# A change to a kernel

A Trainium2 kernel in raw Bass for eight cores. Each change is traced through the code before it is run; then its result is given, and at the end why.

## The inputs

From the reference program:

~~~python
D_MODEL = 1024
BATCH = 8
SEQ = 4096
DEPTH = 2
N_EVEN = (DEPTH + 1) // 2
N_ODD = DEPTH // 2
D_A = D_MODEL // 2
CONV_WIDTH = 31
CONV_PAD = CONV_WIDTH // 2
N_POOL = 4
POOL_WINDOWS = (2, 4, 8, 16)
D_B = D_MODEL // 2
G_POOL = D_B // N_POOL
N_FOURIER = 4
D_C = D_MODEL // 2
H_C = D_C // N_FOURIER
N_SGU = 4
D_D = D_MODEL // 2
H_D = D_D // N_SGU
CHUNK = 128
D_IN_EVEN = 2 * D_A + D_B
D_IN_ODD = D_C + 2 * D_D
D_MIX = D_A + D_B
D_FF = ((8 * D_MODEL // 3 + 255) // 256) * 256
EPS = 1e-6
kernel_name = "hybrid_conv_pool_fourier_sgu_encoder"
def setup_inputs(seed: int = 0) -> dict:
    key = jax.random.key(seed)
    ks = jax.random.split(key, 24)
    f32 = jnp.float32
    nrm = lambda k, shape, scale: jax.random.normal(k, shape, f32) * scale
    return {
        'x': jax.random.normal(ks[0], (BATCH, SEQ, D_MODEL), f32),
        'mix_norm_g': 1.0 + nrm(ks[1], (DEPTH, D_MODEL), 0.02),
        'ffn_norm_g': 1.0 + nrm(ks[2], (DEPTH, D_MODEL), 0.02),
        'ev_w_in': nrm(ks[3], (N_EVEN, D_MODEL, D_IN_EVEN), D_MODEL ** -0.5),
        'ev_conv_w': nrm(ks[4], (N_EVEN, CONV_WIDTH, D_A), CONV_WIDTH ** -0.5),
        'ev_conv_b': nrm(ks[5], (N_EVEN, D_A), 0.02),
        'ev_ln_g': 1.0 + nrm(ks[6], (N_EVEN, D_A), 0.02),
        'ev_ln_b': nrm(ks[7], (N_EVEN, D_A), 0.02),
        'ev_pool_w': nrm(ks[8], (N_EVEN, N_POOL, G_POOL, G_POOL), G_POOL ** -0.5),
        'ev_pool_scale': 1.0 + nrm(ks[9], (N_EVEN, N_POOL, G_POOL), 0.02),
        'ev_w_out': nrm(ks[10], (N_EVEN, D_MIX, D_MODEL), D_MIX ** -0.5),
        'od_w_in': nrm(ks[11], (N_ODD, D_MODEL, D_IN_ODD), D_MODEL ** -0.5),
        'od_fourier_w': nrm(ks[12], (N_ODD, N_FOURIER, H_C, H_C), H_C ** -0.5),
        'od_v_ln_g': 1.0 + nrm(ks[13], (N_ODD, N_SGU, H_D), 0.02),
        'od_v_ln_b': nrm(ks[14], (N_ODD, N_SGU, H_D), 0.02),
        'od_spatial_w': nrm(ks[15], (N_ODD, N_SGU, CHUNK, CHUNK), CHUNK ** -0.5),
        'od_spatial_b': 1.0 + nrm(ks[16], (N_ODD, N_SGU, CHUNK), 0.02),
        'od_w_out': nrm(ks[17], (N_ODD, D_MIX, D_MODEL), D_MIX ** -0.5),
        'ffn_w_gate': nrm(ks[18], (DEPTH, D_MODEL, D_FF), D_MODEL ** -0.5),
        'ffn_w_up': nrm(ks[19], (DEPTH, D_MODEL, D_FF), D_MODEL ** -0.5),
        'ffn_w_down': nrm(ks[20], (DEPTH, D_FF, D_MODEL), D_FF ** -0.5),
        'final_norm_g': 1.0 + nrm(ks[21], (D_MODEL,), 0.02),
    }
~~~

## The kernel

This version passes the check below. Parts that the changes do not touch are left out, as marked.

~~~python
import numpy as np
from contextlib import ExitStack
import concourse.bass as bass
import concourse.mybir as mybir
from concourse.bass_utils import run_bass_kernel_spmd
F32 = mybir.dt.float32
BF16 = mybir.dt.bfloat16
AF = mybir.ActivationFunctionType
ALU = mybir.AluOpType
S = 4096
D = 1024
DFF = 2816
NT = S // 128
NJ = DFF // 128
EPS = 1e-6
KB = 1024
NSLOT = 4
# ... lines 18 to 22 left out
    def to(self, *key):
        self.n += self.step
        self.count[key] = self.n
        return self.sem, self.step
    def at(self, *key):
        return self.sem, (self.step if self.known is None else self.known[key])
# ... lines 29 to 33 left out
    def wait_ge(self, *events):
        for sem, n in events:
            if n and self.passed.get(id(sem), 0) < n:
                self.engine.wait_ge(sem, n)
                self.passed[id(sem)] = n
# ... lines 39 to 90 left out
def program(nc, known):
    T = {n: nc.dram_tensor(n, s, F32, kind="ExternalInput").ap() for n, s in IN_SHAPES.items()}
    out = nc.dram_tensor("out", [NT, 128, D], F32, kind="ExternalOutput").ap()
    xres = nc.dram_tensor("xres", [NT, 128, D], F32, kind="Internal").ap()
    xr1 = nc.dram_tensor("xr1", [NT, 128, D], F32, kind="Internal").ap()
# ... lines 96 to 101 stand in the diff
    hdr_ph = hdr.rearrange("(f t) (q p) d -> f p (t q) d", f=2, p=16)
    es = ExitStack()
    signals = {}
# ... lines 105 to 108 left out
    def landing(name, n=None):
        return signal(name, 16) if n is None else [signal("%s%d" % (name, i), 16) for i in range(n)]
    pe, act, dve, pool, sp = [Queue(e) for e in (nc.tensor, nc.scalar, nc.vector, nc.gpsimd, nc.sync)]
    base = (nc.sbuf_base + 31) // 32 * 32
    taken = [0]
    def tile(name, off, shape, dt):
        taken[0] += 1
        size = int(np.prod(shape)) * (2 if dt == BF16 else 4)
        assert base + off + size <= nc.sbuf_usable_end, name
        return nc.alloc_sbuf_tensor_at("%s_%d" % (name, taken[0]), [128] + list(shape), dt, offset=base + int(off),
                                       align_bytes=16)
    ps = es.enter_context(nc.psum_tensor("ps", [128, 8, 512], F32))
    flat = lambda b: ps[:, b:b + 2, :].rearrange("p b n -> p (b n)")
    BIG = tile("BIG", 0, [NT, 8, 128], BF16)
    sm0 = 206 * KB
    sm = sm0 + 608
# ... lines 125 to 138 left out
    hbe = tile("hb", 148 * KB, [3, D], BF16)
# ... lines 140 to 142 left out
    grow = tile("grow", 170 * KB, [D], F32)
    ones32 = tile("ones32", 174 * KB, [128], F32)
    brow = tile("brow", 205 * KB, [512], BF16)
    onesr = tile("onesr", sm + 224, [1], BF16)
    maskf = tile("mask", sm + 240, [8], BF16)
    pwT = tile("pwT", sm + 256, [4, 128], BF16)
# ... lines 149 to 154 left out
    W01 = tile("Wc", 96 * KB, [2, 4, 48, 8], BF16)
    W23 = tile("Wc", 108 * KB, [2, 4, 48, 8], BF16)
    Wc = [W01[:, 0], W01[:, 1], W23[:, 0], W23[:, 1]]
# ... lines 158 to 164 stand in the diff
    wo = [tile("w_out", 152 * KB, [8, D], BF16), tile("w_out", 168 * KB, [8, D], BF16)]
    wgu = [tile("wgu", 168 * KB, [NSLOT, 2, 8, 128], BF16), tile("wgu", 152 * KB, [NSLOT, 2, 8, 128], BF16)]
    xr = tile("xr", 184 * KB, [3, D], F32)
    xp = [tile("xp", 108 * KB, [2, D], F32), tile("xp", 72 * KB, [4, D], F32)]
    hbp = [tile("hbp", 96 * KB, [4, D], BF16), tile("hbp", 88 * KB, [4, D], BF16)]
    hbr = tile("hb", 196 * KB, [2, D], BF16)
    tmp = tile("tmp", 204 * KB, [512], F32)
    gT = tile("gT", 64 * KB, [NJ, 1024], BF16)
    wd = tile("wd", 108 * KB, [NJ, D], BF16)
# ... lines 174 to 181 stand in the diff
    second = {k: [tile("second", o + 7 * KB + 2 * KB * i, [512], F32) for i in range(2)] for k, o in spare.items()}
    fourth = {k: tile("fourth", o + 11 * KB, [512], F32) for k, o in spare.items()}
    h_last = tile("h_last", 166 * KB, [D], BF16)
    w_od = tile("w_in", 160 * KB, [3, 8, 512], BF16)
    hst = tile("hst", 64 * KB, [16, D], BF16)
# ... lines 187 to 205 left out
    bso = tile("bst", sm, [4, 4, 6], F32)
    mvo = tile("mv", sm + 384, [2, 4, 4, 2], F32)
    rso = tile("rs", sm + 640, [2, 4, 4], F32)
    x_ld, x_next, w_ld = landing("x_ld", 8), landing("x_next", 4), landing("w_ld", 6)
    grow_ld, ident_ld, wsh_ld, conv_ld, evec_ld = [landing(n) for n in ("grow_ld", "ident_ld", "wsh_ld", "conv_ld",
                                                                        "evec_ld")]
    pedge_ld, gbc_ld = landing("pedge_ld"), landing("gbc_ld")
# ... lines 213 to 218 stand in the diff
    four_ld, gate_ld, vln_ld, ctm_ld, gcs_ld = [landing(n) for n in ("four_ld", "gate_ld", "vln_ld", "ctm_ld", "gcs_ld")]
    c_st, last_st = landing("c_st", 4), landing("last_st", 2)
    warmed, gain, prod, trp, utp, gv, pqm, cvm, wfm, lnt, opm, gu, dn = [signal(n) for n in (
        "warmed", "gain", "prod", "trp", "utp", "gv", "pqm", "cvm", "wfm", "lnt", "opm", "gu", "dn")]
    cm, um, vm, svm, setm, f1m, fxm, fgm = [signal(n) for n in ("cm", "um", "vm", "svm", "setm", "f1m", "fxm", "fgm")]
    squares, copied, hT_act, uto, gsig, pqo, cvo, wfa, lno, lns, silu = [signal(n) for n in (
        "squares", "copied", "hT_act", "uto", "gsig", "pqo", "cvo", "wfa", "lno", "lns", "silu")]
    co, m3o, ug, vg, f_act = [signal(n) for n in ("co", "m3o", "ug", "vg", "f_act")]
    init, scaled, wsum, hsum, summed, hT_dve, umul, pooled, wgen, gscaled, wfv, bn, aggr, lnm, added, mul = [signal(n) for n in (
        "init", "scaled", "wsum", "hsum", "summed", "hT_dve", "umul", "pooled", "wgen", "gscaled", "wfv", "bn", "aggr", "lnm", "added", "mul")]
    sbr, vst, vag, vno, svo, f_dve = [signal(n) for n in ("sbr", "vst", "vag", "vno", "svo", "f_dve")]
# ... lines 230 to 245 left out
        return b
    def halves(o, i):
# ... lines 248 to 253 stand in the diff
    def quarter(rows_, q):
        return rows_.rearrange("(g p) (q n) -> q p g n", p=32, q=4)[q]
# ... lines 256 to 263 left out
    def h_stage(t):
        return h_last[:] if t == 15 else BIG[:, t + 1].rearrange("p k q -> p (k q)") if t < 15 else hst[:, t - 16]
# ... lines 266 to 278 left out
    def v_row(t):
        if t < 4:
            return vnl[:, t]
        if t < 8:
# ... lines 283 to 289 stand in the diff
        inside = {}
        order = [("op", t, ring[t % len(ring)]) for t in range(8)]
        n = 0
        for c in range(4):
            for kind, t0 in ((("op", 8 * c + 8),) if c < 3 else ()) + (("ff", 8 * c),):
                for t in range(t0, t0 + 8):
                    order.append((kind, t, n % 3))
                    n += 1
        for kind, t, s in order:
            row_slot[l, kind, t] = s
            row_before[l, kind, t] = inside.get(s)
            inside[s] = (kind, t)
    def row(l, kind, t):
        s = row_slot[l, kind, t]
        return xr[:, s] if s < 3 else xp[l][:, s - 3]
    def row_ld(l, kind, t):
        return rows[row_slot[l, kind, t]].at("ld", l, kind, t)
    def row_st(l, kind, t):
        return rows[row_slot[l, kind, t]].at("st", l, kind, t)
# ... lines 309 to 317 left out
    def slices(c):
        if c == 0:
            return [(j, 0) for j in range(4)] + [(j, 1) for j in range(4)] + [(j, h) for j in range(4, NJ) for h in (0, 1)]
        return [(j, h) for j in range(NJ) for h in (0, 1)]
# ... lines 322 to 335 left out
    def tensor_engine():
# ... lines 337 to 394 left out
        def fold(g):
            b = take(2, ("wf", g), wfa.at(g), wfv.at(g))
            pe.wait_ge(wo_ld[2 + g // 2].at(0), pooled.at("weights"))
# ... lines 398 to 400 left out
        def ln_transpose(n):
            t0, t1 = 2 * n, 2 * n + 2
            b = take(2, ("ln", n), lns.at(n))
            pe.wait_ge(lno.at(t1 - 1), ident_ld.at())
            for t in range(t0, t1):
                for c in range(4):
                    last = mm(ps[:, b + t - t0, c * 128:(c + 1) * 128], lhsT=columns(v_row(t), c),
                              rhs=ident[:], start=True, stop=True)
            last.then_inc(*lnt.to(n))
        def out_proj(l, t, part=None):
# ... lines 411 to 414 left out
            for nh in range(2):
                for kk in order if part is None else order[4 * part:4 * part + 4]:
                    pe.wait_ge(wo_ld[kk // 2].at(l))
                    if l == 0 and kk >= 4:
                        pe.wait_ge(wfa.at(kk - 4), wfv.at(kk - 4), pooled.at("done", t // 16))
                    elif l == 0:
                        pe.wait_ge(lns.at(t // 2))
                    elif kk >= 4:
                        pe.wait_ge(svo.at(t))
                    else:
                        pe.wait_ge(f_act.at("g", 3, 7), f_dve.at("g", 3, 6))
                    last = mm(ps[:, b + nh, :], lhsT=BIG[:, t, kk, :], rhs=wo[l][:, kk, nh * 512:(nh + 1) * 512],
                              start=kk == 4, stop=kk == 3)
                last.then_inc(*opm.to(l, t, part, nh))
        def gate_up(l, c, j, h):
            n = c * NJ + j
            t0 = c * 8 + h * 4
            for w in range(2):
                b = take(1, ("gu", l, n, h, w), (mul if w else silu).at(l, n, h))
                pe.wait_ge(wgu_ld[n % NSLOT].at(l, n), *[hT(l, t) for t in range(t0, t0 + 4)])
                for kk in range(8):
                    last = mm(ps[:, b, :], lhsT=wgu[l][:, n % NSLOT, w, kk, :], rhs=BIG[:, t0:t0 + 4, kk, :],
                              start=kk == 0, stop=kk == 7)
# ... lines 438 to 443 stand in the diff
        def product(l, c, j, name):
            n, t0 = c * NJ + j, c * 8
            w, s = {"P1": (0, None), "P2": (1, None), "P3": (2, 3), "P4": (4, None), "P5": (3, 0), "P6": (6, 1),
                    "P7": (5, 2)}[name]
            if name == "P1":
                bank(j % 2, ("Y", l, n), mul.at(l, n, 0))
                pe.wait_ge(wsl_ld[n % 3].at(l, n), *[hT(l, t) for t in range(t0, t0 + 8)])
                pe.wait_ge(hsum.at(l, c, 3))
            elif name == "P2":
                bank(4, ("X", l, n), summed.at(l, n, "gate 0"))
            elif name == "P7":
                bank(2 + j % 2, ("Z", l, n), summed.at(l, n, "gate 1"))
            elif name == "P6":
                pe.wait_ge(copied.at(l, n, "P1"))
            elif name == "P5":
                pe.wait_ge(copied.at(l, n, "P1 + P6"))
            elif name == "P3":
# ... lines 461 to 469 left out
            last.then_inc(*prod.to(l, n, name))
        def sevenths(l, c):
            for j in range(NJ):
# ... lines 473 to 479 left out
                if j:
                    product(l, c, j - 1, "P4")
# ... lines 482 to 486 left out
            down(l, c, 0, {10: "P3", 16: "P4"})
        def down(l, c, i, beside={}):
# ... lines 489 to 492 left out
            for nh in range(2):
                for j in js:
                    if nh == 0 and j in beside:
                        product(l, c, NJ - 1, beside[j])
                    pe.wait_ge(mul.at(l, c * NJ + j, i // 4), wd_ld[wd_group(l, j)].at(l))
                    last = mm(ps[:, b + nh, :], lhsT=gT[:, j, i * 128:(i + 1) * 128],
                              rhs=wd[:, j, nh * 512:(nh + 1) * 512], start=j == js[0], stop=j == js[-1])
# ... lines 500 to 506 stand in the diff
                    continue
                for j, h in slices(c):
                    if c == 0 and h == 0 and j < 4:
                        if j < 3:
                            to_channels((l, 5 + j), hb_op(l, 5 + j), hT(l, 5 + j))
                        elif l == 0:
# ... lines 513 to 515 left out
                    if l == 0 and c == 0 and h == 0 and j in (4, 6, 8, 10):
                        ln_transpose(2 + j // 2)
                    if h == 1:
                        for t in op_at(c, j, 1):
                            out_proj(l, t)
# ... lines 521 to 527 stand in the diff
            last = mm(ps[:, 6 + h, :], lhsT=ones32[0:1, :], rhs=grow[0:1, h * 512:(h + 1) * 512], start=True, stop=True)
        last.then_inc(*gain.to())
        tr_in(0)
# ... lines 531 to 648 left out
        def channels(h, pairs):
            for n in pairs:
                b = take(1, ("fx", h, n), f_emptied("x", h, n))
                pe.wait_ge(m3o.at(3), f_act.at("1", h, 7))
                if h:
                    pe.wait_ge(f_dve.at("1", h, 6))
# ... lines 655 to 719 left out
    def scalar_engine():
# ... lines 721 to 776 left out
        def ln_silu(n):
            b, t0, t1 = bank_of["ln", n], 2 * n, 2 * n + 2
            act.wait_ge(evec_ld.at(), pooled.at("done", 0), lnt.at(n))
            for c in range(4):
                last = activation(out=BIG[:, t0:t1, c, :],
                                  in_=ps[:, b:b + 2, c * 128:(c + 1) * 128], func=AF.Silu,
                                  scale=evec[:, 0, c:c + 1], bias=evec[:, 1, c:c + 1])
                if c == 3:
                    last.then_inc(*lns.to(n))
# ... lines 786 to 794 left out
        def square_ff(l, t):
# ... lines 796 to 798 left out
            elif t % 8 == 1 and t < 24:
                act.wait_ge(hT_dve.at(l, t + 14))
            elif l == 0:
                act.wait_ge(mix_st[t % 2].at(t - 2))
            square(("mix" if l == 0 else "fin", t), hbr[:, t % 2], row(l, "ff", t))
        def copy_out(l, c, j, name, o, *ready):
            n = c * NJ + j
            act.wait_ge(prod.at(l, n, {"P1": "P1", "P1 + P6": "P6", "P1 + P6 + P5": "P5"}[name]), *ready)
# ... lines 807 to 812 left out
        def sevenths(l, c):
            for j in range(NJ + 1):
                n = c * NJ + j
                if j:
# ... lines 817 to 835 stand in the diff
                    act.wait_ge(gu.at(l, n, h, 0), *tmp_free(l, n, h))
                    activation(out=tmp[:], in_=ps[:, bank_of["gu", l, n, h, 0], :],
                               func=AF.Silu).then_inc(*silu.to(l, n, h))
                    if l == 0 and c == 0 and h == 0 and j in (4, 6, 8, 10):
                        ln_silu(2 + j // 2)
# ... lines 841 to 848 left out
                                    ln_norm(8 + m)
                for i in range(11):
# ... lines 851 to 857 stand in the diff
            for c in range(4):
                for j, h in slices(c):
                    before[l, c * NJ + j, h] = prior
                    prior = (l, c * NJ + j, h)
        def tmp_free(l, n, h):
            return [mul.at(*before[l, n, h])] if before[l, n, h] else []
# ... lines 864 to 943 left out
        def u_out(tg, c):
            act.wait_ge(um.at(tg, c))
            if tg >= 3:
                act.wait_ge(svo.at(4 * tg - 9))
# ... lines 948 to 960 left out
        def positions_out(h, n):
            act.wait_ge(f1m.at(h, n))
            activation(out=A[:, :, 16 * n:16 * n + 16].rearrange("p r (i j) -> p i r j", i=4),
                       in_=ps[:, bank_of["f1", h, n], :].rearrange("p (i r j) -> p i r j", i=4, j=4),
                       func=AF.Copy).then_inc(*f_act.to("1", h, n))
        def channels_mixed(h, n):
            act.wait_ge(fxm.at(h, n))
            activation(out=Y[:, n], in_=ps[:, bank_of["fx", h, n], :].rearrange("p (b d) -> p b d", b=2),
                       func=AF.Copy).then_inc(*f_act.to("x", h, n))
        def twiddled(h, n):
            act.wait_ge(fgm.at(h, n))
            activation(out=BIG[:, :, h, :].rearrange("d t (a b) -> d t a b", b=32)[:, :, :, 4 * n:4 * n + 4],
                       in_=ps[:, bank_of["fg", h, n], :].rearrange("d (b t a) -> d t a b", b=4, a=4),
                       func=AF.Copy).then_inc(*f_act.to("g", h, n))
# ... lines 975 to 1028 left out
    def vector_engine():
# ... lines 1030 to 1042 left out
        def turn(key, t, stage, *ready):
            dve.wait_ge(*ready)
            nc.vector.transpose(out=turned(BIG[:, t, :, :]), in_=to_turn(stage)).then_inc(*hT_dve.to(*key))
# ... lines 1046 to 1060 left out
        def pool_unit(f, sl, g, step):
# ... lines 1062 to 1066 left out
            dve.wait_ge(pooled.now())
            if step == 0:
# ... lines 1069 to 1072 left out
                tt(out=s0[:, 0:15, ja:jb], in0=X(0, 15, qa, qb), in1=X(1, 16, qa, qb),
                   op=ALU.add).then_inc(*pooled.to(f, sl, g, "pairs"))
                n = 64 - ja + (1 if sl == 0 else 0)
                dve.wait_ge(pooled.now())
                tt(out=s0[:, 15, ja:ja + n], in0=line(X(15, 16, qa, qa + n)), in1=line(X(0, 1, qa + 1, qa + 1 + n)),
                   op=ALU.add).then_inc(*pooled.to(f, sl, g, "wrap"))
                if sl == 1 and f == 0:
                    r0 = BIG[:, 16:32, 4 + g, 0]
                    tt(out=s0[:, 0:6, 65], in0=r0[:, 0:6], in1=r0[:, 1:7],
                       op=ALU.add).then_inc(*pooled.to(f, sl, g, "right"))
                    tt(out=s0[:, 15:16, 64], in0=line(X(15, 16, 127, 128)), in1=r0[:, 0:1],
                       op=ALU.add).then_inc(*pooled.to(f, sl, g, "corner"))
                elif sl == 1:
                    memset(s0[:, 0:15, 65:66], 0.0).then_inc(*pooled.to(f, sl, g, "right"))
                    copy(out=s0[:, 15, 64:65], in_=line(X(15, 16, 127, 128))).then_inc(*pooled.to(f, sl, g, "corner"))
                if left is not None:
                    x0 = line(X(0, 1, q0, q0 + 1))
                    if isinstance(left, int):
                        memset(s0[:, 0:15, 0:1], 0.0).then_inc(*pooled.to(f, sl, g, "none"))
                        dve.wait_ge(pooled.now())
                        copy(out=s0[:, 15, 0:1], in_=x0).then_inc(*pooled.to(f, sl, g, "first"))
                    else:
                        memset(s0[:, 0:8, 0:1], 0.0).then_inc(*pooled.to(f, sl, g, "none"))
                        tt(out=s0[:, 8:15, 0], in0=left[:, 0:7], in1=left[:, 1:8],
                           op=ALU.add).then_inc(*pooled.to(f, sl, g, "halo"))
                        tt(out=s0[:, 15, 0:1], in0=left[:, 7:8], in1=x0,
                           op=ALU.add).then_inc(*pooled.to(f, sl, g, "first"))
            elif step <= g:
                a, o, sh = S[:, (step - 1) % 2], S[:, step % 2], 1 << step
                tt(out=o[:, 0:16 - sh, :], in0=a[:, 0:16 - sh, :], in1=a[:, sh:16, :],
                   op=ALU.add).then_inc(*pooled.to(f, sl, g, step, 0))
                tt(out=o[:, 16 - sh:16, 0:65], in0=a[:, 16 - sh:16, 0:65], in1=a[:, 0:sh, 1:66],
                   op=ALU.add).then_inc(*pooled.to(f, sl, g, step, 1))
            else:
# ... lines 1107 to 1110 left out
                if at_edge:
                    dve.wait_ge(pedge_ld.at(f))
                    tt(out=sub[:, 0:n], in0=S[:, g % 2, 16 - half:16, 0] if f == 0 else S[:, g % 2, 17 - w:16 - half, 64],
                       in1=rc, op=ALU.mult).then_inc(*pooled.to(f, sl, g, "edge mean"))
                    dve.wait_ge(pooled.now())
                    tt(out=sub[:, 0:n], in0=sub[:, 0:n], in1=BIG[:, top + e0:top + e1, 4 * hi + g, qe],
                       op=ALU.subtract).then_inc(*pooled.to(f, sl, g, "edge"))
                    dve.wait_ge(pooled.now())
                stt(out=BIG[:, top + half:top + 16, 4 + g, q0:q0 + 64], in0=a[:, 0:16 - half, 1:65], scalar=1.0 / w,
                    in1=X(half, 16, q0, q0 + 64), op0=ALU.mult,
                    op1=ALU.subtract).then_inc(*pooled.to(f, sl, g, "mean"))
                stt(out=BIG[:, top:top + half, 4 + g, q0:q0 + 64], in0=a[:, 16 - half:16, 0:64], scalar=1.0 / w,
                    in1=X(0, half, q0, q0 + 64), op0=ALU.mult,
                    op1=ALU.subtract).then_inc(*pooled.to(f, sl, g, "mean 0"))
                if at_edge:
                    dve.wait_ge(pooled.now())
                    copy(out=BIG[:, top + e0:top + e1, 4 + g, qe],
                         in_=sub[:, 0:n]).then_inc(*pooled.to(f, sl, g, "edge out"))
                if (sl, g) == (1, 3):
                    pooled.count["done", f] = pooled.n
        def pool_start(f):
# ... lines 1132 to 1134 left out
            for i in range(2):
                memset(S[:, i, :, 65:66], 0.0).then_inc(*pooled.to(f, "zero", i))
# ... lines 1137 to 1171 left out
        def add_op(l, t):
            b = bank_of["op", l, t]
            x = row(l, "op", t)
            dve.wait_ge(row_ld(l, "op", t), opm.at(l, t, 1 if l == 0 and t < 2 else None, 1))
# ... lines 1176 to 1184 left out
        def weight_sums(l, n):
            w = wgu[l][:, n % NSLOT]
            g0, g1, u0, u1 = w[:, 0, 0:4, :], w[:, 0, 4:8, :], w[:, 1, 0:4, :], w[:, 1, 4:8, :]
            dve.wait_ge(gu.at(l, n, 1, 1), parts_st[n % NSLOT].at(l, n))
            tt(out=g0, in0=u0, in1=g0, op=ALU.subtract).then_inc(*wsum.to(l, n, "T1"))
            tt(out=u0, in0=u1, in1=u0, op=ALU.subtract).then_inc(*wsum.to(l, n, "T3"))
            dve.wait_ge(wsum.at(l, n, "T3"))
            tt(out=u1, in0=u1, in1=g0, op=ALU.subtract).then_inc(*wsum.to(l, n, "T2"))
            dve.wait_ge(wsum.at(l, n, "T2"))
            tt(out=g1, in0=g1, in1=u1, op=ALU.subtract).then_inc(*wsum.to(l, n, "T4"))
        def activation_sums(l, c):
# ... lines 1196 to 1202 stand in the diff
            tt(out=s[1], in0=s[0], in1=part(0, 0), op=ALU.subtract).then_inc(*hsum.to(l, c, 1))
            dve.wait_ge(hsum.at(l, c, 1))
            tt(out=s[3], in0=part(0, 1), in1=s[1], op=ALU.subtract).then_inc(*hsum.to(l, c, 3))
        def add_half(l, t, nh):
            x = row(l, "op", t)[:, nh * 512:(nh + 1) * 512]
            dve.wait_ge(row_ld(l, "op", t), opm.at(l, t, None, nh))
            tt(out=x, in0=x, in1=ps[:, bank_of["op", l, t, nh], :], op=ALU.add).then_inc(*added.to(l, "op", t, nh))
            added.count[l, "op", t] = added.n
        def gate_or_up(l, c, j, name, o, ready, b):
            n = c * NJ + j
            dve.wait_ge(copied.at(l, n, ready), prod.at(l, n, b))
            tt(out=o, in0=o, in1=ps[:, bank_of["X" if b == "P2" else "Z", l, n], :],
               op=ALU.add).then_inc(*summed.to(l, n, name))
        def sevenths(l, c):
            for j in range(NJ + 1):
# ... lines 1218 to 1224 left out
                if j:
                    dve.wait_ge(silu.at(l, n - 1, 0), prod.at(l, n - 1, "P3"))
                    tt(out=gT[:, j - 1, 0:512], in0=first[l, c][(j - 1) % 2][:], in1=ps[:, bank_of["Y", l, n - 1], :],
                       op=ALU.mult).then_inc(*mul.to(l, n - 1, 0))
                    gate_or_up(l, c, j - 1, "gate 1", second[l, c][(j - 1) % 2][:], "P1 + P6", "P4")
                for t in op_at(c, j, 1) if j < NJ else []:
                    add_half(l, t, 1)
                if j:
                    dve.wait_ge(silu.at(l, n - 1, 1), summed.at(l, n - 1, "up 1"))
                    tt(out=gT[:, j - 1, 512:1024], in0=second[l, c][(j - 1) % 2][:], in1=fourth[l, c][:],
                       op=ALU.mult).then_inc(*mul.to(l, n - 1, 1))
# ... lines 1236 to 1242 left out
        def feed_forward(l):
            units = list(UNITS)
            def pool_next(n):
                for _ in range(n):
# ... lines 1247 to 1255 stand in the diff
                    if c == 0 and h == 0 and j == 3 and l == 0:
                        dve.wait_ge(gscaled.at(1), *gain_after[0])
# ... lines 1258 to 1262 left out
                    dve.wait_ge(silu.at(l, n, h), gu.at(l, n, h, 1))
                    tt(out=gT[:, j, h * 512:(h + 1) * 512], in0=tmp[:], in1=ps[:, bank_of["gu", l, n, h, 1], :],
                       op=ALU.mult).then_inc(*mul.to(l, n, h))
# ... lines 1266 to 1277 left out
                    if c == 0 and l == 0:
                        if j == 4:
                            for g in range(4):
                                copy(out=hx2[:, g, :], in_=BIG[:, 24:32, 4 + g, 63]).then_inc(*pooled.to(1, "halo", g))
# ... lines 1282 to 1284 left out
                        for m in range(4):
# ... lines 1286 to 1288 left out
                                ln_shift(8 + m)
                            if j == 2 * m + 1:
# ... lines 1291 to 1303 stand in the diff
                    if l == 1 and t == NT - 1:
                        break
# ... lines 1306 to 1340 left out
        for t in range(7, NT):
# ... lines 1342 to 1344 left out
            if t == 16:
                pool_start(0)
                for g in range(4):
                    dve.wait_ge(pqo.at(3, 3))
                    copy(out=hx[:, g, :], in_=BIG[:, 8:16, g, 127]).then_inc(*pooled.to(0, "halo", g))
# ... lines 1350 to 1354 left out
        for g in range(4):
            ts(out=pwT[:, g, :], in0=pwT[:, g, :], scalar1=evec[:, 2, g:g + 1], scalar2=None,
               op0=ALU.mult).then_inc(*pooled.to("weights", g))
# ... lines 1358 to 1407 left out
        def gated(t):
            tg, ti = divmod(t, 4)
            dve.wait_ge(svm.at(t), ug.at(tg, 3))
            tt(out=BIG[:, t, 4:8, :], in0=ps[:, bank_of["sv", t], :].rearrange("p (h q) -> p h q", h=4),
               in1=uT[:, tg % 3, :, ti * 128:(ti + 1) * 128], op=ALU.mult).then_inc(*svo.to(t))
# ... lines 1413 to 1418 left out
        def positions_out(h, n):
            dve.wait_ge(f1m.at(h, n))
            copy(out=A[:, :, 16 * n:16 * n + 16].rearrange("p r (i j) -> p i r j", i=4),
                 in_=ps[:, bank_of["f1", h, n], :].rearrange("p (i r j) -> p i r j", i=4,
                                                             j=4)).then_inc(*f_dve.to("1", h, n))
        def channels_mixed(h, n):
            dve.wait_ge(fxm.at(h, n))
            copy(out=Y[:, n], in_=ps[:, bank_of["fx", h, n], :].rearrange("p (b d) -> p b d",
                                                                         b=2)).then_inc(*f_dve.to("x", h, n))
        def twiddled(h, n):
            dve.wait_ge(fgm.at(h, n))
            copy(out=BIG[:, :, h, :].rearrange("d t (a b) -> d t a b", b=32)[:, :, :, 4 * n:4 * n + 4],
                 in_=ps[:, bank_of["fg", h, n], :].rearrange("d (b t a) -> d t a b", b=4,
                                                             a=4)).then_inc(*f_dve.to("g", h, n))
# ... lines 1433 to 1485 left out
    def gpsimd_engine():
        tt, dma = nc.gpsimd.tensor_tensor, nc.gpsimd.dma_start
# ... lines 1488 to 1493 left out
        def load_w(w, h):
            c0 = 256 * h
            dma(out=w_ev[:, w, :, c0:c0 + 256],
                in_=T["ev_w_in"][w].rearrange("k p n -> p k n")[:, :, c0:c0 + 256]).then_inc(*w_ld[2 * w + h].to("ev"))
        def load_x(t):
            dma(out=x_row(t), in_=T["x"][t]).then_inc(*x_sem(t).to(t))
        def load_w_out(l):
            for i in (4, 6, 0, 2):
                o, i_ = halves(wo[l][:, i:i + 2, :].rearrange("p k n -> p (k n)"),
                               T[("ev_w_out", "od_w_out")[l]][i:i + 2].rearrange("k b p n -> (k b) p n"))
                dma(out=o, in_=i_).then_inc(*wo_ld[i // 2].to(l))
        def ln_root(n):
# ... lines 1506 to 1509 left out
                pool.wait_ge(lno.at(LN_GROUPS[LN_BEFORE[n]][1] - 1))
            tt(out=o, in0=mv[:, n % 2, 0:m, 1], in1=cst2[:, 1, 0:m], op=ALU.add).then_inc(*lsum.to(n))
# ... lines 1512 to 1524 stand in the diff
                pool.wait_ge(fgm.at(3, 7))
# ... lines 1526 to 1542 stand in the diff
            if l == 0 and j >= 6:
                pool.wait_ge(lno.at(16 + j - 6))
            elif l == 0:
                pool.wait_ge(pooled.at("done", 1))
            elif 10 <= j < 18:
                pool.wait_ge(vnp.at(NT - 1))
            else:
                pool.wait_ge(fgm.at(3, 7))
            o, i = halves(wd[:, j, :], T["ffn_wd"][l, j])
            dma(out=o, in_=i).then_inc(*wd_ld[wd_group(l, j)].to(l))
# ... lines 1553 to 1561 stand in the diff
                    for n in wd_at(l, j) if c == 0 else []:
                        fetch_down(l, n)
                    if l == 0 and c == 0:
                        for m in range(4):
                            if j == 2 * m + 1:
# ... lines 1567 to 1575 stand in the diff
                    for i in range(3):
                        dma(out=w_od[:, i, :, :],
                            in_=T["od_w_in"][i].rearrange("k p n -> p k n")).then_inc(*w_ld[2 * i].to("od"))
# ... lines 1579 to 1584 stand in the diff
        dma(out=ident[:], in_=T["ident"]).then_inc(*ident_ld.to())
        for t in range(1, 4):
            load_x(t)
# ... lines 1588 to 1603 left out
        for t in range(7, NT):
            if t + 5 < NT:
                inverse_root(("in", t + 5))
            if t == 9:
                o, i = halves(wsh[:].rearrange("p a b -> p (a b)"), T["ev_conv"])
                dma(out=o, in_=i).then_inc(*wsh_ld.to())
            if t == 12:
                dma(out=maskf[:], in_=T["mask"]).then_inc(*conv_ld.to())
                dma(out=brow[0:1, :], in_=T["ev_conv_b"]).then_inc(*conv_ld.to())
                dma(out=pwT[:], in_=T["ev_pool_wT"]).then_inc(*conv_ld.to())
# ... lines 1614 to 1616 left out
        pool.wait_ge(pooled.at("done", 0), umul.at(NT - 1))
# ... lines 1618 to 1627 left out
        for o, n in ((cs128[:], "cs128"), (fw[:], "od_fourier_w"), (f32m[:], "f32m")):
            dma(out=o, in_=T[n]).then_inc(*four_ld.to())
        for o, n in ((swT[:], "od_spatial_wT"), (sel8[0:8, :], "sel8"), (sb8[0:8, :], "od_spatial_b"),
                     (blT[0:8, :], "od_vln_b")):
            dma(out=o, in_=T[n]).then_inc(*gate_ld.to())
# ... lines 1633 to 1645 left out
        for i in range(NT):
            if i in (16, 18):
                o, i_ = halves(gcs[:, (i - 16) // 2].rearrange("p a b -> p (a b)"), T["gcs"][(i - 16) // 2])
                dma(out=o, in_=i_).then_inc(*gcs_ld.to())
# ... lines 1650 to 1673 left out
    def sync_engine():
        dma = nc.sync.dma_start
        def load_x(t):
            if t >= 10:
                sp.wait_ge(w_ld[2 * WP].at("ev"), w_ld[2 * WP + 1].at("ev"))
            elif t >= 8:
                sp.wait_ge(w_ld[2 * WA + 1].at("ev"))
            if t >= 8:
                sp.wait_ge(scaled.at("in", t - 8 if t < 12 else t - 4))
            dma(out=x_row(t), in_=T["x"][t]).then_inc(*x_sem(t).to(t))
        def load_edge(f):
            if f:
                sp.wait_ge(gscaled.at("up"))
            dma(out=ptmp[f][1][:], in_=T["pedge"]).then_inc(*pedge_ld.to(f))
        def load_gain(i, t):
            dma(out=t[:], in_=T["norm_g"][i]).then_inc(*gbc_ld.to(i))
        def load_row(l, kind, t):
            slot, prior = row_slot[l, kind, t], row_before[l, kind, t]
            if prior:
                sp.wait_ge(row_st(l, *prior))
                if prior[0] == "op":
                    sp.wait_ge(scaled.at(l, prior[1]))
                elif l == 0:
                    sp.wait_ge(scaled.at("mix", prior[1]))
            if kind == "ff":
                sp.wait_ge(row_st(l, "op", t))
            elif l == 1:
                for i in range(15, -1, -1):
                    sp.wait_ge(row_st(0, "ff", t // 16 * 16 + i))
            src = (xres, xr1)[l] if kind == "ff" else (T["x"], xnat)[l]
            dma(out=row(l, kind, t), in_=src[t]).then_inc(*rows[slot].to("ld", l, kind, t))
        def store_op(l, t):
            sp.wait_ge(added.at(l, "op", t))
            dma(out=(xres, xr1)[l][t], in_=row(l, "op", t)).then_inc(*rows[row_slot[l, "op", t]].to("st", l, "op", t))
        def store_ff(l, t):
            r = rows[row_slot[l, "ff", t]]
            if l == 0:
                sp.wait_ge(added.at(0, "ff", t))
                dma(out=xnat_ph[t // 16, t % 16], in_=row(0, "ff", t)).then_inc(*r.to("st", 0, "ff", t))
            else:
                sp.wait_ge(scaled.at("fin", t))
                dma(out=out[t], in_=row(1, "ff", t)).then_inc(*r.to("st", 1, "ff", t))
        def store_h(t):
            sp.wait_ge(scaled.at("mix", t))
            dma(out=hdr_ph[t // 16, t % 16], in_=hbr[:, t % 2]).then_inc(*mix_st[t % 2].to(t))
        def quarter_h(t):
            for i in range(15, -1, -1):
                u = t // 16 * 16 + i
                sp.wait_ge(mix_st[u % 2].at(u))
            sp.wait_ge(mul.at(0, 3 * NJ - 1, 1), opm.at(0, NT - 1, None, 1), prod.at(0, 3 * NJ - 1, "P4"))
            if t >= 8:
                sp.wait_ge(h_quarters[t % 8].at(t - 8))
            if t >= 16:
                sp.wait_ge(dn.at(0, NT - 1, 1))
            for q in range(4):
                dma(out=quartered(h_stage(t)[32 * q:32 * q + 32]),
                    in_=quarter(hdr[t], q)).then_inc(*h_quarters[t % 8].to(t))
        def quarter_op(l, t):
            sp.wait_ge(op_spill.at(l, t))
            if t % 8:
                sp.wait_ge(hT_dve.at(l, t - 1))
            elif t > 8 and l == 0:
                sp.wait_ge(mix_st[1].at(t - 9))
            for q in range(4):
                dma(out=quartered(hbr[32 * q:32 * q + 32, 1]),
                    in_=quarter(hop[l, t], q)).then_inc(*op_quarters.to(l, t))
# ... lines 1740 to 1745 stand in the diff
            dma(out=wst[l, n % NJ][:, 0:2], in_=w[:, 0].rearrange("p (h k) q -> p h (k q)", h=2)).then_inc(
                *parts_st[s].to(l, n))
            dma(out=wst[l, n % NJ][:, 2], in_=w[:, 1, 4:8].rearrange("p k q -> p (k q)")).then_inc(*parts_st[s].to(l, n))
        def store_sums(l, n):
            w, s = wgu[l][:, n % NSLOT], n % NSLOT
            sp.wait_ge(wsum.at(l, n, "T4"))
            dma(out=wst[l, n % NJ][:, 3:7],
                in_=w.rearrange("p w (h k) q -> p (w h) (k q)", h=2)).then_inc(*sums_st[s].to(l, n))
# ... lines 1754 to 1763 stand in the diff
                        load_row(l, "op", t)
                    for t in op_at(c, j, 1):
# ... lines 1766 to 1769 left out
                        load_edge(1)
                    if l == 0 and c == 0 and j == 10:
# ... lines 1772 to 1779 stand in the diff
                    if i >= 3 and l == 0:
                        store_h(t - 3)
                    if 2 <= i < 10 and (l == 0 or t - 2 < NT - 1):
# ... lines 1783 to 1788 stand in the diff
            load_x(t)
        for t in range(7, NT):
# ... lines 1791 to 1794 left out
        sp.wait_ge(pqm.at(7, 3))
        load_gain(1, gbc1)
        for t in range(5):
            sp.wait_ge(cvm.at((9, 11, 11, 15, 15)[t], 1))
# ... lines 1799 to 1806 left out
        sp.wait_ge(*[c_st[i].at(28 + i) for i in range(4)])
        dma(out=ctm[:].rearrange("p g c -> p (g c)"),
            in_=cdr.rearrange("(p g) c -> p (g c)", g=32)).then_inc(*ctm_ld.to())
        sp.wait_ge(scaled.at("mix", NT - 1))
        load_gain(3, gbc3)
        sp.wait_ge(f1m.at(3, 7))
        for t in range(4):
            load_row(1, "op", t)
        sp.wait_ge(svo.at(NT - 1))
# ... lines 1816 to 1821 left out
        sp.wait_ge(gscaled.at(3))
        load_gain(4, gfin)
        feed_forward(1)
        sp.wait_ge(scaled.at("last", 0))
        dma(out=out[NT - 1][:, 0:512], in_=row(1, "ff", NT - 1)[:, 0:512]).then_inc(*last_st[0].to())
        sp.wait_ge(last_st[0].at(), *[row_st(1, "ff", t) for t in (NT - 4, NT - 3, NT - 2)])
# ... lines 1828 to 1843 left out
def prep_inputs(inputs):
# ... lines 1845 to 1859 left out
    gu = np.stack([wg, wu], axis=0).transpose(1, 4, 3, 0, 2, 5).reshape(2, NJ, 128, 4, 512)
# ... lines 1861 to 1898 left out
~~~

## The check

Each version is built for the chip and then run in the instruction-level simulator with its race detector on. The run must end, and the outputs must be finite and agree with the reference within bounds. A version can fail by a data race, a semaphore race, a deadlock, NaN or inf, wrong values, a read of memory that it has not written, or a refusal by the build. The simulator fills memory that was never written with NaN and refuses most reads of bytes that still belong to an earlier tile.

## Change 1, to the kernel above

~~~diff
--- before.py
+++ after.py
@@ -96,6 +96,7 @@
     xnat = nc.dram_tensor("xnat", [NT, 128, D], F32, kind="Internal").ap()
     hdr = nc.dram_tensor("hdr", [NT, 128, D], BF16, kind="Internal").ap()
     wst = nc.dram_tensor("wst", [2, NJ, 128, 7, 512], BF16, kind="Internal").ap()
+    parked = nc.dram_tensor("parked", [2, 128, 7, D], BF16, kind="Internal").ap()
     hop = nc.dram_tensor("hop", [2, NT, 128, D], BF16, kind="Internal").ap()
     cdr = nc.dram_tensor("cdr", [S, 512], BF16, kind="Internal").ap()
     xnat_ph = xnat.rearrange("(f t) (q p) d -> f p (t q) d", f=2, p=16)
@@ -158,7 +159,6 @@
     gbc1 = tile("gbc", 116 * KB, [D], F32)
     vnl = tile("vn", 104 * KB, [4, 512], BF16)
     vnh = tile("vnh", 196 * KB, [4, 512], BF16)
-    vn31 = tile("vn31", sm + 256, [512], BF16)
     bst = tile("bst", sm, [4, 6], F32)
     mv = tile("mv", sm + 96, [2, 4, 2], F32)
     rs = tile("rs", sm + 160, [2, 2, 4], F32)
@@ -174,8 +174,8 @@
     gbc2 = tile("gbc", 200 * KB, [D], F32)
     gbc3 = tile("gbc", 202 * KB, [D], F32)
     gfin = tile("gbc", 200 * KB, [D], F32)
-    hs = {c: tile("hs", 16 * KB * (c - 1), [4, 4, 512], BF16) for c in (2, 3)}
-    spare = {(l, c): (0, 152 * KB + 16 * KB * l)[c - 2] for l in range(2) for c in (2, 3)}
+    hs = {c: tile("hs", 16 * KB * (c - 1), [4, 4, 512], BF16) for c in (1, 2, 3)}
+    spare = {(l, c): (48 * KB, 0, 152 * KB + 16 * KB * l)[c - 1] for l in range(2) for c in (1, 2, 3)}
     w0 = (168 * KB, 152 * KB)
     wsl = {(l, c): [tile("wsl", o, [7, 4, 128], BF16) for o in (w0[l], w0[l] + 7 * KB, spare[l, c])] for l, c in spare}
     first = {(l, c): [tile("first", o, [512], F32) for o in (204 * KB, w0[l] + 14 * KB)] for l, c in spare}
@@ -213,6 +213,7 @@
     mix_st = landing("mix_st", 2)
     op_spill, op_quarters = landing("op_spill"), landing("op_quarters")
     parts_st, sums_st, wsl_ld = landing("parts_st", NSLOT), landing("sums_st", NSLOT), landing("wsl_ld", 3)
+    park_st, park_ld = landing("park_st"), landing("park_ld")
     wo_ld, wgu_ld, wd_ld = landing("wo_ld", 4), landing("wgu_ld", NSLOT), landing("wd_ld", 4)
     rows = landing("rows", 7)
     h_quarters = landing("h_quarters", 8)
@@ -248,6 +249,7 @@
         return o.rearrange("p (b n) -> p b n", n=512), i.rearrange("b p n -> p b n")
     WP, WA, WG = 0, 1, 2
     LN_GROUPS = [(2 * i, 2 * i + 2) for i in range(8)] + [(16, 20), (20, 24), (24, 28), (28, 32)]
+    LN_LATE = (12, 13, 14, 15, 8, 9, 10, 11)
     LN_BEFORE = {2: 0, 3: 1, 4: 2, 5: 3, 8: 4, 6: 8, 9: 5, 7: 9, 10: 6, 11: 7}
     GATES = [(0, 0), (1, 0), (2, 0), (3, 0), (0, 1), (1, 1), (2, 1), (3, 1), (4, 0), (4, 1)]
     sc = 1.0 / np.sqrt(4096.0 * 128.0)
@@ -283,7 +285,7 @@
             return vnh[:, t - 4]
         if t < 16:
             return vnl[:, t % 4]
-        return BIG[:, t + 1, 0:4, :].rearrange("p c q -> p (c q)") if t < NT - 1 else vn31[:]
+        return BIG[:, t, 0:4, :].rearrange("p c q -> p (c q)")
     row_slot, row_before = {}, {}
     for l in range(2):
         ring = [0, 1, 2, 3, 4] if l == 0 else [3, 4, 5, 6, 0, 1, 2]
@@ -438,6 +440,8 @@
                 last.then_inc(*gu.to(l, n, h, w))
         def half_out_proj(l, t, nh):
             o = bank(5, ("op", l, t, nh), added.at(l, "op", t, nh))
+            if 24 <= t < 31:
+                pe.wait_ge(park_ld.at(l))
             for kk in (4, 5, 6, 7, 0, 1, 2, 3):
                 last = mm(o, lhsT=BIG[:, t, kk, :], rhs=wo[l][:, kk, nh * 512:(nh + 1) * 512], start=kk == 4, stop=kk == 3)
             last.then_inc(*opm.to(l, t, None, nh))
@@ -500,7 +504,7 @@
                 last.then_inc(*dn.to(l, t, nh))
         def feed_forward(l):
             for c in range(4):
-                if c >= 2:
+                if c:
                     sevenths(l, c)
                     for i in range(1, 8):
                         down(l, c, i)
@@ -521,7 +525,7 @@
                 for i in range(8):
                     down(l, c, i)
                     if l == 0 and c == 0:
-                        ln_transpose(8 + i)
+                        ln_transpose(LN_LATE[i])
         warmup(12, 0)
         pe.wait_ge(init.at("ones32"), grow_ld.at())
         for h in range(2):
@@ -817,19 +821,20 @@
                     copy_out(l, c, j - 1, "P1 + P6 + P5", fourth[l, c][:], mul.at(l, n - 2, 1))
                 if j < NJ:
                     copy_out(l, c, j, "P1", first[l, c][j % 2][:],
-                             *([mul.at(l, n - 2, 0)] if j > 1 else [mul.at(l, n - 1 - j, 1), sums_st[3].at(l, 2 * NJ - 1)]))
+                             *([mul.at(l, n - 2, 0)] if j > 1 else [mul.at(l, n - 1 - j, 1), sums_st[3].at(l, NJ - 3)]))
                     silu_of(l, c, j, 0)
                     copy_out(l, c, j, "P1 + P6", second[l, c][j % 2][:],
-                             *([mul.at(l, n - 2, 1)] if j > 1 else [opm.at(l, NT - 1, None, 1)] if c == 3 else []))
+                             mul.at(l, n - 2, 1) if j > 1 else
+                             (park_st.at(l), prod.at(l, 2 * NJ - 1, "P4"), opm.at(l, NT - 1, None, 1))[c - 1])
                 if j:
                     silu_of(l, c, j - 1, 1)
                 for t in op_at(c, j, 1) if j < NJ else []:
                     square_op(l, t)
         def feed_forward(l):
             for c in range(4):
-                if c >= 2:
+                if c:
                     sevenths(l, c)
-                for j, h in slices(c) if c < 2 else []:
+                for j, h in slices(c) if c == 0 else []:
                     n = c * NJ + j
                     if c == 0 and h == 0 and j < 3:
                         channels_out((l, 5 + j), 5 + j)
@@ -851,7 +856,7 @@
                     if 2 <= i < 10 and not (l == 1 and c * 8 + i - 2 == NT - 1):
                         square_ff(l, c * 8 + i - 2)
                     if l == 0 and c == 0 and i < 8:
-                        ln_silu(8 + i)
+                        ln_silu(LN_LATE[i])
         before = {}
         prior = None
         for l in range(2):
@@ -1196,7 +1201,7 @@
             part = lambda h, k: BIG[:, 8 * c + 4 * h:8 * c + 4 * h + 4, 4 * k:4 * k + 4, :].rearrange("p t k q -> p k t q")
             s = [hs[c][:, i].rearrange("p k (t q) -> p k t q", t=4) for i in range(4)]
             dve.wait_ge(*[hT(l, t) for t in range(8 * c, 8 * c + 8)])
-            dve.wait_ge(*([gu.at(l, 2 * NJ - 1, 1, 1)] if c == 2 else [prod.at(l, 3 * NJ - 1, "P4")]))
+            dve.wait_ge(gu.at(l, NJ - 1, 1, 1) if c == 1 else prod.at(l, c * NJ - 1, "P4"))
             tt(out=s[0], in0=part(1, 0), in1=part(1, 1), op=ALU.add).then_inc(*hsum.to(l, c, 0))
             tt(out=s[2], in0=part(0, 0), in1=part(1, 0), op=ALU.subtract).then_inc(*hsum.to(l, c, 2))
             dve.wait_ge(hsum.at(l, c, 0))
@@ -1247,9 +1252,9 @@
                     if units:
                         pool_unit(1, *units.pop(0))
             for c in range(4):
-                if c >= 2:
+                if c:
                     sevenths(l, c)
-                for j, h in slices(c) if c < 2 else []:
+                for j, h in slices(c) if c == 0 else []:
                     n = c * NJ + j
                     if c == 0 and h == 0 and j == 0:
                         scale_op(l, 7)
@@ -1291,13 +1296,12 @@
                                 ln_stat(4 + m)
                             if j == 2 * m + 4:
                                 ln_stat(8 + m, 1)
-                    if c == 1:
-                        weight_sums(l, n)
+                    weight_sums(l, n)
                     if c == 0 and j == 14:
                         gain_scaled(2 if l == 0 else 4, gbc2 if l == 0 else gfin, (gbc2 if l == 0 else gfin)[:])
                 for t in op_at(c, NJ, 5):
                     turn_op(l, t)
-                if c in (1, 2):
+                if c < 3:
                     activation_sums(l, c + 1)
                 for i in range(8):
                     t = c * 8 + i
@@ -1512,13 +1516,11 @@
             pool.wait_ge(lsum.at(n))
             tt(out=o, in0=o, in1=cst2[:, 0, 0:m], op=ALU.pow).then_inc(*lroot.to(n))
         def fetch(l, n):
-            if n >= 2 * NJ:
+            if n >= NJ:
                 return
             s = n % NSLOT
-            if n >= NJ + NSLOT:
+            if n >= NSLOT:
                 pool.wait_ge(sums_st[s].at(l, n - NSLOT))
-            elif n >= NSLOT:
-                pool.wait_ge(gu.at(l, n - NSLOT, 1, 1))
             elif l == 0:
                 pool.wait_ge(cvm.at(2 * s + 1, 1))
             else:
@@ -1526,17 +1528,13 @@
             o, i = halves(wgu[l][:, s].rearrange("p a b c -> p (a b c)"), T["ffn_wgu"][l, n % NJ])
             dma(out=o, in_=i).then_inc(*wgu_ld[s].to(l, n))
         def fetch_sums(l, n):
-            if not 2 * NJ <= n < 4 * NJ:
-                return
             c, s = n // NJ, n % 3
-            if n < 2 * NJ + 3:
-                pool.wait_ge(*[sums_st[m % NSLOT].at(l, m) for m in range(2 * NJ - NSLOT, 2 * NJ)])
+            if n < NJ + 3:
+                pool.wait_ge(*[sums_st[m % NSLOT].at(l, m) for m in range(NJ - NSLOT, NJ)])
             else:
                 pool.wait_ge(prod.at(l, n - 3, "P4"))
-            if c == 3 and s == 2:
-                pool.wait_ge(opm.at(l, NT - 1, None, 1))
-            if n >= 2 * NJ + 3 and n < 2 * NJ + NJ:
-                pool.wait_ge(sums_st[(n - NJ) % NSLOT].at(l, n - NJ))
+            if s == 2:
+                pool.wait_ge((park_st.at(l), prod.at(l, 2 * NJ - 1, "P4"), opm.at(l, NT - 1, None, 1))[c - 1])
             dma(out=wsl[l, c][s][:].rearrange("p a k q -> p (a k q)"),
                 in_=wst[l, n % NJ].rearrange("p a n -> p (a n)")).then_inc(*wsl_ld[s].to(l, n))
         def fetch_down(l, j):
@@ -1553,9 +1551,9 @@
         def feed_forward(l):
             for c in range(4):
                 for j in range(NJ):
-                    if c < 2 and (c == 0 or j):
-                        fetch(l, c * NJ + j + NSLOT - c)
-                    elif c >= 2:
+                    if c == 0 and j:
+                        fetch(l, j + NSLOT - 1)
+                    elif c and j < NJ - 3:
                         fetch_sums(l, c * NJ + j + 3)
                     for t in op_at(c, j, 1):
                         inverse_root((l, t))
@@ -1567,9 +1565,9 @@
                                 ln_root(4 + m)
                             if j == 2 * m + 4:
                                 ln_root(8 + m)
-                if c == 1:
-                    for n in range(3):
-                        fetch_sums(l, 2 * NJ + n)
+                for n in range(NJ * (c + 1), NJ * (c + 1) + 3) if c < 3 else []:
+                    if c or n % 3 < 2:
+                        fetch_sums(l, n)
                 if l == 0 and c == 3:
                     pool.wait_ge(prod.at(0, 4 * NJ - 1, "P4"), mul.at(0, 4 * NJ - 1, 1), opm.at(0, NT - 1, None, 1),
                                  hT_dve.at("mix", 15))
@@ -1579,6 +1577,8 @@
                 for t in range(c * 8, c * 8 + 8):
                     if l == 0 or t < NT - 1:
                         inverse_root(("mix" if l == 0 else "fin", t))
+                    if c == 0 and t == 6:
+                        fetch_sums(l, NJ + 1)
         nc.gpsimd.memset(cst2[:, 0, :], -0.5).then_inc(*consts.to("power"))
         nc.gpsimd.memset(cst2[:, 1, :], float(EPS)).then_inc(*consts.to("eps"))
         nc.gpsimd.memset(epsd[:], float(D * EPS)).then_inc(*consts.to("epsd"))
@@ -1740,6 +1740,16 @@
         def spill_op(l, t):
             sp.wait_ge(scaled.at(l, t))
             dma(out=hop[l, t], in_=hb_op(l, t)).then_inc(*op_spill.to(l, t))
+        def park(l):
+            if l == 0:
+                sp.wait_ge(*[lns.at(n) for n in LN_LATE[:4]])
+                sp.wait_ge(pooled.at("done", 1))
+            else:
+                sp.wait_ge(svo.at(NT - 1), f_act.at("g", 3, 7), f_dve.at("g", 3, 6))
+            dma(out=parked[l], in_=BIG[:, 24:31].rearrange("p t k q -> p t (k q)")).then_inc(*park_st.to(l))
+        def unpark(l):
+            sp.wait_ge(park_st.at(l), prod.at(l, 2 * NJ - 1, "P4"), mul.at(l, 2 * NJ - 1, 1))
+            dma(out=BIG[:, 24:31].rearrange("p t k q -> p t (k q)"), in_=parked[l]).then_inc(*park_ld.to(l))
         def store_parts(l, n):
             w, s = wgu[l][:, n % NSLOT], n % NSLOT
             sp.wait_ge(wgu_ld[s].at(l, n))
@@ -1754,10 +1764,12 @@
         def feed_forward(l):
             for c in range(4):
                 for j in range(NJ):
-                    if c == 1:
-                        store_parts(l, NJ + j)
+                    if c == 0:
+                        store_parts(l, j)
                         if j:
-                            store_sums(l, NJ + j - 1)
+                            store_sums(l, j - 1)
+                        if l == 1 and j == 0:
+                            park(1)
                     for t in op_at(c, j, 2):
                         spill_op(l, t)
                     for t in op_at(c, j, -2):
@@ -1772,8 +1784,10 @@
                         load_gain(2, gbc2)
                     if l == 0 and c == 3 and 1 <= j < 17:
                         quarter_h(j - 1)
+                if c == 0:
+                    store_sums(l, NJ - 1)
                 if c == 1:
-                    store_sums(l, 2 * NJ - 1)
+                    unpark(l)
                 load_row(l, "ff", c * 8)
                 for i in range(11):
                     t = c * 8 + i
@@ -1783,6 +1797,8 @@
                         store_ff(l, t - 2)
                     if 1 <= i < 8:
                         load_row(l, "ff", t)
+                    if l == 0 and c == 0 and i == 5:
+                        park(0)
         load_x(0)
         dma(out=grow[0:1, :], in_=T["norm_g"][0][0:1, :]).then_inc(*grow_ld.to())
         for t in range(8, 14):
~~~

### Trace

1. Hunks in order.
- DRAM `parked` [2,128,7,D] is added.
- `vn31` is dropped.
- `hs` gains key 1 (offset 0); `spare` gains c=1 at 48 KB, and through it `wsl`, `first`, `second`, `fourth`.
- Landings `park_st`, `park_ld` are added.
- `LN_LATE` is added; `v_row` for t>=16 becomes `BIG[:, t, 0:4]`.
- `half_out_proj` waits `park_ld` for 24..30.
- PE, ACT and DVE use `sevenths` from c=1; the late LN order changes.
- ACT `copy_out` waits are re-keyed.
- `activation_sums` runs for c=1; `weight_sums` runs in c=0.
- Pool `fetch` stops at NJ; `fetch_sums` starts at NJ, with new waits and placing.
- SP gains `park` and `unpark`; `store_parts` and `store_sums` move to c=0.

2. Space at 48 KB. `BIG` has 2 KB per t, so 48 KB is t=24. `wsl` slot 2 is 7·4·128·2 = 7 KB (48..55), `second` is 2×2 KB (55..59) and `fourth` 2 KB (59..61). Tiles 24..30 cover 48..62 KB. Parking seven tiles is enough, and t=31 is untouched. Both sides of the copy are [128,7,1024] BF16, SBUF to DRAM, legal on SP.

3. Does `park(0)` read finished data? Columns 0:4 of 24..30 come from `ln_silu(12..15)`. SP waits `lns.at(n)` for `LN_LATE[:4]` = 12..15. Columns 4:8 come from the f=1 pooling, covered by `pooled.at("done", 1)`. `park(1)` waits `svo.at(NT - 1)`, `f_act.at("g", 3, 7)` and `f_dve.at("g", 3, 6)`, the producers that `out_proj` names for layer 1. Closed.

4. Who overwrites the parked bytes first? Pool's n=23 (23%3=2) waits `park_st`. ACT's "P1 + P6" for j=0 and 1 takes entry c-1=0, again `park_st`. `fourth` is first written at j=1, later in the same ACT queue. DVE adds into `second` only after `copied`. Closed.

5. Restoration. `unpark` waits `prod.at(l, 43, "P4")` and `mul.at(l, 43, 1)`. P4 of 43 is issued inside `down(l, 1, 0)` at j=16, after P3 at j=10, and matmuls complete in program order as the Trainium skill's TensorE page states, so slot 2 reads are finished. `mul(...,1)` is DVE's last read of `second` and `fourth`. The reader for t=24..30 waits `park_ld`. SP blocks in `unpark` before `load_row(l, "ff", 8)`; does P4 of 43 need that row? `product` and `down` read `BIG`, `wsl`, `hs`, `gT` and `wd`, so the printed lines show no loop.

6. LN renaming. Old v_row(23) sat in tile 24, which `ln_silu(12)` would now overwrite before `ln_transpose(11)`. With the new `v_row`, pair n reads tiles 2n and 2n+1, and `ln_silu(n)` writes the same tiles after `lnt.at(n)`, issued on the last transpose of the pair. In place is safe. PE and ACT both follow `LN_LATE`, so `lnt` and `lns` values rise in the same order. t=31 no longer needs `vn31`. The newly early byte range is tile 16 columns 0:4; pooling for f=1 reads `4 + g`, and `r0` and `hx2` also use `4 + g`. The `ln_norm` body is left out, so other users of tile 16 cannot be excluded, but no printed one appears.

7. `half_out_proj` for 16..23 in c=1 has none of `out_proj`'s waits. Is anything unordered? `wo_ld`, `wfa` and `wfv` were waited by `out_proj` on 8..15 on the same PE queue. Pool waited `pooled.at("done", 1)` before `wd` loads, which PE waited in c=0. `lns(8..11)` are now the last four `ln_silu` calls of c=0, i=4..7. PE's P6 at n=22 waits `copied.at(l, n, "P1")`, an ACT instruction after all of them, and the skill's PSUM page calls ScalarE's queue strict FIFO. The exact place of the first half projection within j is left out; if it follows P6, the order holds.

8. `hs[1]`, 0..16 KB, is tiles 0..7. Its writer waits `gu.at(l, 21, 1, 1)`, the last gate/up matmul of c=0. `hs[2]` (tiles 8..15) waits `prod.at(l, 43, "P4")`, after c=1's reads; `hs[3]` waits 65. c=2's spare at 0 overlays `hs[1]`: both `fetch_sums` n=44 (s=2) and `copy_out` wait P4 of 43. c=3's spare overlays `wo[l]`: `opm.at(l, NT - 1, None, 1)`. Closed.

9. Fetch indices. Pre-loop slots hold n=0..3; j=1 fetches 4, j=18 fetches 21, j=19 is refused. `fetch(4)` waits `sums_st[0].at(l, 0)`. After c=0: n=22 (s=1) and 24 (s=0); 23 follows at t=6. Then c=1, j=0..18 gives 25..43; the tail gives 44, 45, 46; c=2 gives 47..65; the tail 66..68; c=3 ends at 87. Each n appears once. From n=25 no sums wait remains, but the first fetch waits all four slots at m=18..21, the last users. The per-slot counts are cumulative, and `weight_sums` already waited `parts_st`. Closed.

10. Slot reuse of `wgu`. `weight_sums` waits `gu.at(l, n, 1, 1)` and `parts_st`; the next load waits `sums_st`. The `first` buffer at w0+14 KB lies in slot 3, last used at n=19 = `NJ - 3`. The other, at 204 KB, is `tmp`, and waits `mul.at(l, NJ-1, 1)`. For j=1, n-1-j is again NJ-1. Closed.

11. Could `weight_sums` run twice per n in c=0? The old c=1 loop also had h=0 and 1 with the same call, so a skip for h=0 belongs to lines 1266 to 1277, left out; the `hx2` copy at `j == 4` needs the same skip.

12. Deadlock in c=0? Pool at j waits `sums_st(j-1)`, SP at j waits `wsum(j-1)`, DVE at j-1 needs `silu(j-1, 1)`. Pool's `ln_root(8+m)` comes at j=2m+4 after a wait on wsum(2m+3), which DVE issues before that j's statistics. Rows are loaded at lag -2, ahead of use. `load_edge(1)` now sits behind `store_sums`; its j is left out, so DVE needing the edge earlier cannot be ruled out. The gain load at j=10 precedes its use at j=14.

13. Deadlock around the park? Pool waits `park_st` after `inverse_root` for t=6; SP parks at i=5. SP's earlier `store_h(2)` needs roots already issued by Pool, and the lns 12..15 come at ACT i=0..3. PE c=1 n=22 does not need n=23. No cycle.

14. Banks. c=1 enters explicit banks 0..5 straight from c=0's `take`, as c=2 did from c=1; the bodies of `bank` and `take` and the start of `down` are left out. `gT` rewrites follow `prod`, issued after all of c=0's `down` matmuls.

15. Weighing. The riskiest new access is the reuse of `BIG[:, 24:31]`, closed by `park_st` on both writers and by `park_ld` on PE. No certain fault was met; remaining doubt is the SP position of `load_edge(1)`, tile 16, and the first half projection in c=1. The forecast is a pass.

Verdict before the run: it passes the check (chance of passing: 73 in 100).

### Result

The version passed the check.

## Why change 1 passed

A near version deadlocked:

~~~text
DeadlockException: Deadlock detected!
simulate(): machine quiescent with 5 timeline(s) still parked — deadlock:
  Core 0: DVE waits for PL, PL waits for SP, SP waits for DVE.
  Core 0: DVE is stuck at I-18843 (EventSemaphore, just before kernel.py:1039): root (Sem242) is 48 and must be >= 49. PL I-22775 (TensorTensor, kernel.py:1497) would add 1, but comes 6 instructions after I-22769, where PL is stuck; 111 more instructions would add to it.
[cut]
~~~

From that version to this one:

~~~diff
--- before.py
+++ after.py
@@ -1566,6 +1566,7 @@
                             if j == 2 * m + 4:
                                 ln_root(8 + m)
-                for n in range(3) if c < 3 else []:
-                    fetch_sums(l, (c + 1) * NJ + n)
+                for n in range(NJ * (c + 1), NJ * (c + 1) + 3) if c < 3 else []:
+                    if c or n % 3 < 2:
+                        fetch_sums(l, n)
                 if l == 0 and c == 3:
                     pool.wait_ge(prod.at(0, 4 * NJ - 1, "P4"), mul.at(0, 4 * NJ - 1, 1), opm.at(0, NT - 1, None, 1),
@@ -1577,4 +1578,6 @@
                     if l == 0 or t < NT - 1:
                         inverse_root(("mix" if l == 0 else "fin", t))
+                    if c == 0 and t == 6:
+                        fetch_sums(l, NJ + 1)
         nc.gpsimd.memset(cst2[:, 0, :], -0.5).then_inc(*consts.to("power"))
         nc.gpsimd.memset(cst2[:, 1, :], float(EPS)).then_inc(*consts.to("eps"))
~~~

The weakest place is the Pool fetch of n=23, the first `s == 2` slice, which waits `park_st.at(l)`. In layer 0 SP issues `park(0)` at i=5 of its row loop, behind `store_h(0)` to `store_h(2)`. Each waits `scaled.at("mix", t)`, and DVE's scaling needs Pool's `inverse_root`.

The near version called `fetch_sums` for 22, 23 and 24 before the root loop. Pool then waited for a park that SP could reach only after roots queued behind that wait. The message shows this ring: DVE waits for root 49 with 48 present, Pool waits for SP, SP waits for DVE. I-22775, which would add one, stands 6 instructions after Pool's stuck I-22769. A count of 32 "in" roots plus 16 "op" roots gives 48, so the missing one is likely "mix" 0; SP likely stood at `store_h(0)`. The printed part of the message names neither.

Now `if c or n % 3 < 2:` leaves 23 out, and `if c == 0 and t == 6:` issues it after roots 0 to 6. `park(0)` stands behind no later `store_h` than `store_h(2)`; its own waits are for `lns` 12 to 15, from ACT's i=0 to 3, and `pooled.at("done", 1)`, which Pool's `fetch_down` already awaits in c=0, so it can run. The rule comes from the code: a wait on an in-order queue must not stand ahead of the work that lets its signal be given. Layer 1 parks at j=0.

The trace in hindsight. The forecast was right. Step 13 decided it: it set Pool's `park_st` wait after the root for t=6 against SP's park at i=5, behind `store_h(2)`. Step 15 named the reuse of `BIG[:, 24:31]` the riskiest new access and did not list that ordering among its doubts.



Steps 6, 7, 11, 12 and 14 rested partly on left-out lines. The pass settles, for the simulator, step 12's doubt over `load_edge(1)`, step 6's over tile 16 and step 7's over the first half projection. The chip was not run.

To carry over. When a change adds a wait to an in-order queue for another queue's signal, list what that other queue must pass before it signals, and check that the first queue has issued its share of that work ahead of the wait.
